# A change to a kernel

A Trainium2 kernel in raw Bass. Each change is traced through the code before it is run; then its result is given, and at the end why.

## The inputs

From the reference program:

~~~python
D_MODEL = 2048
BATCH = 1
SEQ = 256
DEPTH = 1
HEAD_DIM = 128
N_ATT_HEADS = 8
N_KV_GROUPS = 2
HEADS_PER_GROUP = N_ATT_HEADS // N_KV_GROUPS
ATT_WIDTH = N_ATT_HEADS * HEAD_DIM
KV_WIDTH = N_KV_GROUPS * HEAD_DIM
N_CONV_GROUPS = 8
CONV_WIDTH = N_CONV_GROUPS * HEAD_DIM
MIX_WIDTH = ATT_WIDTH + CONV_WIDTH
N_MIX_GROUPS = N_ATT_HEADS + N_CONV_GROUPS
N_BRANCH = 3
CMP_BLOCK = 32
CMP_STRIDE = 16
CMP_HIDDEN = 512
SLC_BLOCK = 64
N_SELECT = 16
WINDOW = 512
Q_BLOCK = 128
CONV_K = 3
PEER_HEADS = 8
N_KEYS = 128
N_EXPERTS = N_KEYS * N_KEYS
PEER_QDIM = 256
PEER_HALF = PEER_QDIM // 2
PEER_TOPK = 16
TOKEN_CHUNK = 128
ALPHA = (2.0 * DEPTH) ** 0.25
BETA = (8.0 * DEPTH) ** -0.25
LN_EPS = 1e-5
RMS_EPS = 1e-6
NEG_INF = -1e30
FORCE_BONUS = 1e4
SPLIT_SIZES = (ATT_WIDTH, KV_WIDTH, KV_WIDTH, KV_WIDTH, KV_WIDTH, KV_WIDTH, KV_WIDTH,
               N_ATT_HEADS * N_BRANCH, CONV_WIDTH, CONV_WIDTH, CONV_WIDTH)
IN_WIDTH = sum(SPLIT_SIZES)
def setup_inputs(seed: int = 0) -> dict:
    key = jax.random.key(seed)
    ks = jax.random.split(key, 24)
    L, D = DEPTH, D_MODEL
    nrm = lambda k, shape, sc: jax.random.normal(k, shape, jnp.float32) * sc
    col_scale = np.concatenate([
        np.ones(ATT_WIDTH), np.ones(KV_WIDTH), np.full(KV_WIDTH, BETA), np.ones(KV_WIDTH),
        np.full(KV_WIDTH, BETA), np.ones(KV_WIDTH), np.full(KV_WIDTH, BETA),
        np.ones(N_ATT_HEADS * N_BRANCH), np.full(CONV_WIDTH, BETA), np.ones(CONV_WIDTH),
        np.ones(CONV_WIDTH)]).astype(np.float32)
    return {
        'x': nrm(ks[0], (BATCH, SEQ, D), 1.0),
        'w_in': nrm(ks[1], (L, D, IN_WIDTH), D ** -0.5) * jnp.asarray(col_scale),
        'cmp_k_pos': nrm(ks[2], (L, CMP_BLOCK, HEAD_DIM), 0.1),
        'cmp_k_w1': nrm(ks[3], (L, CMP_BLOCK * HEAD_DIM, CMP_HIDDEN), (CMP_BLOCK * HEAD_DIM) ** -0.5),
        'cmp_k_b1': nrm(ks[4], (L, CMP_HIDDEN), 0.01),
        'cmp_k_w2': nrm(ks[5], (L, CMP_HIDDEN, HEAD_DIM), CMP_HIDDEN ** -0.5),
        'cmp_v_pos': nrm(ks[6], (L, CMP_BLOCK, HEAD_DIM), 0.1),
        'cmp_v_w1': nrm(ks[7], (L, CMP_BLOCK * HEAD_DIM, CMP_HIDDEN), (CMP_BLOCK * HEAD_DIM) ** -0.5),
        'cmp_v_b1': nrm(ks[8], (L, CMP_HIDDEN), 0.01),
        'cmp_v_w2': nrm(ks[9], (L, CMP_HIDDEN, HEAD_DIM), CMP_HIDDEN ** -0.5),
        'conv_w': nrm(ks[10], (L, CONV_K, CONV_WIDTH), 0.5),
        'head_norm_g': 1.0 + nrm(ks[11], (L, MIX_WIDTH), 0.02),
        'w_out': nrm(ks[12], (L, MIX_WIDTH, D), BETA * MIX_WIDTH ** -0.5),
        'ln1_g': 1.0 + nrm(ks[13], (L, D), 0.02),
        'ln1_b': nrm(ks[14], (L, D), 0.01),
        'w_query': nrm(ks[15], (L, D, PEER_HEADS * PEER_QDIM), D ** -0.5),
        'sub_keys': nrm(ks[16], (L, PEER_HEADS, 2, N_KEYS, PEER_HALF), PEER_HALF ** -0.5),
        'expert_u': nrm(ks[17], (L, N_EXPERTS, D), D ** -0.5),
        'expert_v': nrm(ks[18], (L, N_EXPERTS, D), BETA),
        'ln2_g': 1.0 + nrm(ks[19], (L, D), 0.02),
        'ln2_b': nrm(ks[20], (L, D), 0.01),
    }
def setup_inputs(seed=0):
    import zlib
    import numpy as np
    out = dict(_drawn_inputs(seed))
    spreads = {}
    factors = {'cmp_k_pos': 3.051, 'cmp_k_b1': 31.207, 'cmp_v_b1': 2.96, 'ln2_g': 8.508, 'ln2_b': 16.746}
    for name, (base, spread) in spreads.items():
        noise = np.random.default_rng([zlib.crc32(name.encode()), seed]).standard_normal(out[name].shape)
        drawn = base * np.exp(spread * noise) if base else spread * noise
        out[name] = __import__('jax').numpy.asarray(drawn.astype(out[name].dtype))
    for name, factor in factors.items():
        out[name] = (out[name] * factor).astype(out[name].dtype)
    return out
~~~

## The kernel

This version passes the check below. Parts that the changes do not touch are left out, as marked.

~~~python
import concourse.bass as bass
from concourse import mybir
F32 = mybir.dt.float32
F32R = mybir.dt.float32r
BF16 = mybir.dt.bfloat16
U32 = mybir.dt.uint32
ALU = mybir.AluOpType
ACT = mybir.ActivationFunctionType
AX = mybir.AxisListType
P = 128
D = 2048
SEQ = 256
KC = D // P
HD = 128
NH, NG = 8, 2
# ... lines 16 to 23 left out
NCMP = (SEQ - 32) // 16 + 1
# ... lines 25 to 29 left out
HALF = ET // 2
ALPHA = 2.0 ** 0.25
# ... lines 32 to 36 left out
S_KV = 0
# ... lines 38 to 40 left out
S_OUT = S_GRP + NG * GRP_SLOTS
S_Q = S_OUT + 64
S_U = S_Q + 64
S_V = S_U + 4 * ET
def build(nc, x, w_in, cmp_k_pos, cmp_k_w1, cmp_k_b1, cmp_k_w2, cmp_v_pos, cmp_v_w1, cmp_v_b1, cmp_v_w2,
# ... lines 46 to 48 left out
    out_v = out[0].rearrange("(t p) d -> p t d", p=P)
# ... lines 50 to 67 left out
    K = 1024
    o_act = top[0]
    act_hi = at("act_hi", [P, KC, SEQ], F32R)
    act_lo = at("act_lo", [P, KC, SEQ], F32R)
# ... lines 72 to 77 left out
    coef = at("coef", [P, ET, SEQ], F32)
    oc = o_ring + 16 * K
    end_coef = oc + 128 * K
    xh = at("xh", [P, 2, D], F32, oc + 16 * K)
    mix_hi = at("mix_hi", [P, KC, SEQ], F32R, oc + 32 * K)
    mix_lo = at("mix_lo", [P, KC, SEQ], F32R, oc + 48 * K)
    pos = [oc + 64 * K]
    def tmp(name, shape, dt=F32):
        n = 4
        for s in shape[1:]:
            n *= s
        t = at(name, shape, dt, pos[0])
        pos[0] += (n + 31) // 32 * 32
        assert pos[0] <= oc + 112 * K, name
        return t
    kT = tmp("kT", [P, 2, SEQ])
    v_sb = tmp("v_sb", [P, 2, 2, HD])
    o_qT = pos[0]
    qT = tmp("qT", [P, R, SEQ])
# ... lines 97 to 106 left out
    cu = tmp("cu", [P, 2, SEQ + 2])
# ... lines 108 to 120 left out
    norm_g = tmp("norm_g", [P, 2, 4])
    kc_g = tmp("kc_g", [P, 16])
    vc_g = tmp("vc_g", [16, HD])
    ones = tmp("ones", [P, P])
    onerow = tmp("onerow", [1, 32])
# ... lines 126 to 132 stand in the diff
    c_sb = tmp("c_sb", [P, 2, SEQ])
    cv = tmp("cv", [P, 2, SEQ])
    y_sb = tmp("y_sb", [P, 8, SEQ])
    sq = tmp("sq", [P, 8, SEQ])
    assert pos[0] <= oc + 116 * K
# ... lines 138 to 147 left out
    ln_g = at("ln_g", [P, D], F32, oc + 112 * K)
    ln_b = at("ln_b", [P, D], F32, oc + 120 * K)
    skeys = at("skeys", [P, 16, P], F32, oc + 32 * K)
    skT = at("skT", [P, 16, P], F32, oc + 40 * K)
    qp = at("qp", [P, 2, 2, SEQ], F32, oc + 48 * K)
# ... lines 153 to 176 left out
    g_rest = rtmp("g_rest", [P, SEQ])
# ... lines 178 to 180 left out
    res = at("res", [P, 2, D], F32, o_act)
    c_hi = at("c_hi", [P, 4, SEQ], F32R, o_act + 16 * K)
    c_lo = at("c_lo", [P, 4, SEQ], F32R, o_act + 20 * K)
    l2st = at("l2st", [P, 2, 4, 6], F32, o_act + 24 * K)
    l2mv = at("l2mv", [P, 2, 2], F32, o_act + 25 * K)
    l2rs = at("l2rs", [P, 2], F32, o_act + 25 * K + 64)
    eps2 = at("eps2", [P, 1], F32, o_act + 25 * K + 128)
    ln2g_sb = at("ln2g_sb", [P, D], F32, oc)
    ln2b_sb = at("ln2b_sb", [P, D], F32, oc + 8 * K)
    ident = at("ident", [P, P], F32)
# ... lines 191 to 197 left out
    bank = [nc.alloc_psum_tensor(f"bank{i}", [P, 512], F32) for i in range(8)]
# ... lines 199 to 207 left out
    S = {n: nc.alloc_semaphore(n) for n in names}
    s_w = [nc.alloc_semaphore(f"s_w{i}") for i in range(4)]
    s_x = [nc.alloc_semaphore(f"s_x{i}") for i in range(4)]
# ... lines 211 to 213 left out
    def bview(i, *shape):
        n = 1
        for s in shape:
            n *= s
        names_ = "abc"[:len(shape)]
        if len(shape) == 1:
            return bank[i][:, 0:n]
        return bank[i][:, 0:n].rearrange("p (%s) -> p %s" % (" ".join(names_), " ".join(names_)),
                                         **dict(zip(names_, shape)))
# ... lines 223 to 225 left out
    def _(sp):
        for q in range(4):
            sp.dma_start(xh[:, :, 512 * q:512 * q + 512], x_v[:, :, 512 * q:512 * q + 512]).then_inc(s_x[q], 16)
        def load_w(c, src, after):
            if after is not None:
                sp.wait_ge(S["lo_done"], after)
# ... lines 232 to 237 left out
        with sp.Fori(0, NG) as g:
            for t in range(10):
                for hh in range(2):
                    c = 2 * t + hh
                    after = S_GRP + GRP_SLOTS * g + 4 * (c - 3) if c >= 4 else 4 + 4 * c + (S_GRP + GRP_SLOTS - 16) * g
                    if t < 2:
                        sp.wait_ge(S["lo_done"], after)
                        for b in range(2):
                            src = kv_v[t, bass.ds(g, 1), b].rearrange("g p k c -> p k (g c)")
                            sp.dma_start(w_ring[:, c % 4, :, 128 * b:128 * b + 128],
                                         src[:, 8 * hh:8 * hh + 8, :]).then_inc(s_w[c % 4], 16)
                        continue
                    col = (0, 256, C0, U0, B0, C0 + 256, U0 + 256, B0 + 256)[t - 2] + 512 * g
                    load_w(c, win_v[:, 8 * hh:8 * hh + 8, bass.ds(col, 256)], after)
        for s0, view in ((S_OUT, wout_v), (S_Q, wq_v)):
            with sp.Fori(0, 4) as j:
                for c in range(4):
                    t, hh = divmod(c, 2)
                    load_w(c, view[:, 8 * hh:8 * hh + 8, bass.ds(512 * j + 256 * t, 256)],
                           s0 + 16 * j + 4 * (c - 3))
        def load_u(t, r):
            sp.dma_start(u_ring[:, r, :], eu_v[bass.ds(t, 1)].rearrange("t p d -> p (t d)")).then_inc(s_u[r], 16)
        for r in range(2):
            sp.wait_ge(S["lo_done"], S_U - 8 + 4 * r)
            load_u(r, r)
        with sp.Fori(1, ET // 2) as j:
            for r in range(2):
                sp.wait_ge(S["u_tr"], 8 * j + 4 * r - 4)
                load_u(2 * j + r, r)
        def load_v(ps, i, r):
            sp.dma_start(v_ring[:, r, :, :],
                         ev_v[bass.ds(32 * (ps // 2) + 2 * i + r, 1), ps % 2].rearrange("q p e d -> p (q e) d")
                         ).then_inc(s_v[r], 16)
        for r in range(2):
            sp.wait_ge(S["u_tr"], 4 * ET - 4 + 4 * r)
            load_v(0, 0, r)
        sp.wait_ge(S["slot_used"], S_V)
        sp.dma_start(res[:, :, :], h_v).then_inc(S["s_res"], 16)
        for ps in range(4):
            if ps == 3:
                sp.wait_ge(S["slot_used"], S_V + 2 * 128)
                for row, src in ((ln2g_sb, ln2_g), (ln2b_sb, ln2_b)):
                    sp.dma_start(row[:, :], src.partition_broadcast(P).rearrange("p a d -> p (a d)")
                                 ).then_inc(S["s_ln2row"], 16)
            with sp.Fori(1 if ps == 0 else 0, 16) as i:
# ... lines 283 to 292 stand in the diff
        pool.drain()
        nc.gpsimd.affine_select(out=ident[:, :], in_=ident[:, :], compare_op=ALU.not_equal, fill=1.0,
                                base=0, pattern=[[-1, P]], channel_multiplier=1).then_inc(S["s_ident"], 1)
        for c in range(4):
            pool.dma_start(w1_ring[:, c, :, :], w1_v[0][:, 4 * c:4 * c + 4, :]).then_inc(s_w1[c], 16)
# ... lines 298 to 313 left out
        nc.gpsimd.tensor_scalar(distc[:, :, :], distc[:, :, :], -15.5, None, ALU.add)
# ... lines 315 to 326 left out
            pool.wait_ge(S["lo_done"], S_CMP + 4 * (i - 3))
            pool.dma_start(w1_ring[:, i % 4, :, :], w1_v[i // 8][:, 4 * (i % 8):4 * (i % 8) + 4, :]
                           ).then_inc(s_w1[i % 4], 16)
        pool.wait_ge(S["lo_done"], S_CMP + 64)
        pool.dma_start(ln_g[:, :], ln1_g.partition_broadcast(P).rearrange("p a d -> p (a d)")).then_inc(S["s_lnrow"], 16)
# ... lines 332 to 338 stand in the diff
            pool.wait_ge(S["equal_ready"], n + 1)
            gate = tok_g[:, :, bass.ds(4 * n - 256 * half, 4)].unsqueeze(3).to_broadcast([P, 3, 4, HALF])
            nc.gpsimd.tensor_tensor(hotA[:, b, :, :, :], oneA[:, b, :, :].unsqueeze(1).to_broadcast([P, 3, 4, HALF]),
                                    gate, ALU.mult).then_inc(S["hot_ready"], 1)
        for half in range(2):
            with pool.Fori(0, 32) as j:
# ... lines 345 to 347 left out
    def _(pe):
        def tile(kind, acc, s, lo=0, hi=8):
            for c in range(lo, hi):
                pe.wait_ge(S["lo_done"], s + c + 1)
                r = c % 4
                for kk in range(2):
                    k = 2 * c + kk
                    for b in range(2):
                        o = bank[acc][:, 256 * b:256 * b + 256]
                        half = slice(128 * b, 128 * b + 128)
                        if kind == "T":
                            w = slice(256 * kk + 128 * b, 256 * kk + 128 * b + 128)
                            pairs = ((w_hi[:, r, w], act_hi[:, k, :]), (w_hi[:, r, w], act_lo[:, k, :]),
                                     (w_lo[:, r, w], act_hi[:, k, :]))
                        else:
                            a_hi, a_lo = (act_hi, act_lo) if kind == "V" else (mix_hi, mix_lo)
                            w = slice(256 * kk, 256 * kk + 256)
                            pairs = ((a_hi[:, k, half], w_hi[:, r, w]), (a_hi[:, k, half], w_lo[:, r, w]),
                                     (a_lo[:, k, half], w_hi[:, r, w]))
                        for n, (st, mv) in enumerate(pairs):
# ... lines 368 to 395 stand in the diff
            for k in range(KC):
                o = bank[3][:, 32 * t:32 * t + 24]
                nc.tensor.matmul(o, act_hi[:, k, tk], gw_hi[:, k, :], start=(k == 0), stop=False)
                nc.tensor.matmul(o, act_hi[:, k, tk], gw_lo[:, k, :], start=False, stop=False)
                ins = nc.tensor.matmul(o, act_lo[:, k, tk], gw_hi[:, k, :], start=False, stop=(k == KC - 1))
        ins.then_inc(S["gate_mm"], 1)
# ... lines 402 to 416 left out
        for kv in range(2):
            for m in range(4):
                o = bank[5][:, 128 * kv + 32 * m:128 * kv + 32 * m + 30]
                ins = nc.tensor.transpose(o, hid[0:30, kv, 128 * m:128 * m + 128], ident[0:30, 0:30])
        ins.then_inc(S["hidT_mm"], 1)
# ... lines 422 to 425 left out
        for g in range(NG):
            for m in range(4):
                ins = nc.tensor.matmul(bank[7][0:NCMP, 128 * g:128 * g + 128], hidT[:, 1, m, 15 * g:15 * g + 15],
                                       w2[:, 1, m, :], start=(m == 0), stop=(m == 3))
        ins.then_inc(S["cmp_mm"], 1)
        pe.wait_ge(S["cmp_ok"], 1)
        pe.wait_ge(S["gate_sig"], 1)
        with pe.Fori(0, NG) as g:
            s = S_GRP + GRP_SLOTS * g
            def score(r):
# ... lines 436 to 441 left out
                for t in range(2):
                    ins = nc.tensor.matmul(bank[3][:, 256 + 16 * t:272 + 16 * t], qT[:, r, 128 * t:128 * t + 128],
                                           kc_g[:, :], start=True, stop=True)
                ins.then_inc(S["qk_done"], 1)
            def transpose_probs(r):
# ... lines 447 to 453 left out
                for t in range(2):
                    ins = nc.tensor.transpose(bank[5][0:16, 256 + 128 * t:384 + 128 * t], scc[:, t, :], ident[:, :])
                ins.then_inc(S["pt_done"], 1)
            def attend(r):
# ... lines 458 to 465 left out
                for t, parts in ((0, parts0), (1, parts1)):
                    for n, (vv, pp) in enumerate(parts):
                        ins = nc.tensor.matmul(bank[6][:, 128 * t:128 * t + 128], vv, pp,
                                               start=(n == 0), stop=(n == len(parts) - 1))
                ins.then_inc(S["o_done"], 1)
            pe.wait_ge(S["acc_dve"], 4 * g + 1)
            tile("T", 0, s)
            pe.wait_ge(S["acc_dve"], 4 * g + 2)
            tile("V", 1, s + 8)
            pe.wait_ge(S["acc_act"], 6 * g + 1)
            tile("T", 0, s + 16)
            pe.wait_ge(S["acc_act"], 6 * g + 2)
            tile("T", 1, s + 24)
            pe.wait_ge(S["acc_act"], 6 * g + 3)
            pe.wait_ge(S["grp_ready"], g + 1)
            score(0)
            tile("T", 0, s + 32)
            transpose_probs(0)
            score(1)
            pe.wait_ge(S["acc_act"], 6 * g + 4)
            tile("T", 1, s + 40)
# ... lines 487 to 489 left out
            pe.wait_ge(S["acc_act"], 6 * g + 5)
            tile("T", 0, s + 48)
# ... lines 492 to 494 left out
            pe.wait_ge(S["acc_dve"], 4 * g + 3)
            tile("T", 1, s + 56)
            attend(2)
            transpose_probs(3)
            pe.wait_ge(S["acc_dve"], 4 * g + 4)
            tile("T", 0, s + 64)
            attend(3)
            pe.wait_ge(S["acc_act"], 6 * g + 6)
            tile("T", 1, s + 72, 0, 4)
# ... lines 504 to 510 left out
            tile("T", 1, s + 72, 4, 8)
            mean_square(3)
        pe.wait_ge(S["mix_ready"], 2 * NG - 1)
        with pe.Fori(0, 4) as j:
            for t in range(2):
                pe.wait_ge(S["acc_dve"], 1 + 4 * NG + 2 * j + t)
                tile("M", t, S_OUT + 16 * j + 8 * t, 0, 7)
                pe.wait_ge(S["mix_ready"], 2 * NG)
                tile("M", t, S_OUT + 16 * j + 8 * t, 7, 8)
        pe.wait_ge(S["s_skeys"], 16)
        for n in range(4):
            if n >= 2:
                pe.wait_ge(S["sk_ok"], n - 1)
# ... lines 524 to 534 stand in the diff
                for c in range(2):
                    ins = nc.tensor.matmul(bank[2 + b][:, 256 * t + 128 * c:256 * t + 128 * c + 128],
                                           qp[:, b, c, 128 * t:128 * t + 128],
# ... lines 538 to 552 stand in the diff
            for i in range(4):
                col = 512 * k + 128 * i
                ins = nc.tensor.transpose(bank[4 + k][:, 128 * i:128 * i + 128],
                                          u_ring[:, slot, col:col + 128], ident[:, :])
            ins.then_inc(S["u_tr"], 1)
        def gate_tokens(n, b, q0, q1):
# ... lines 559 to 562 left out
            for q in range(q0, q1):
                for part in range(3):
                    ins = nc.tensor.matmul(bank[2 + b][:, HALF * q:HALF * q + HALF], oneB[:, b, q, :],
                                           hotA[:, b, part, q, :], start=(part == 0), stop=(part == 2))
            if q1 == 4:
                ins.then_inc(S["hot_used"], 1)
        def u_body(i, gated, last):
            for c in range(16):
                tt, k = divmod(c, 4)
                if not (last and c >= 13):
# ... lines 573 to 575 left out
                if k == 0 and not (isinstance(i, int) and 4 * i + tt < 2):
                    pe.wait_ge(S["gelu_done"], 4 * i + tt - 1)
                for n in range(4):
                    dk = 4 * k + n
                    o = bank[tt % 2][:, 0:SEQ]
                    wh, wl = w_hi[:, k, 128 * n:128 * n + 128], w_lo[:, k, 128 * n:128 * n + 128]
                    nc.tensor.matmul(o, wh, act_hi[:, dk, :], start=(dk == 0), stop=False)
                    nc.tensor.matmul(o, wh, act_lo[:, dk, :], start=False, stop=False)
                    ins = nc.tensor.matmul(o, wl, act_hi[:, dk, :], start=False, stop=(dk == KC - 1))
                ins.then_inc(S["slot_used"], 1)
                if gated and c % 4 < 2:
# ... lines 587 to 592 stand in the diff
        pe.wait_ge(S["picks_ok"], 1)
        for n in range(6):
            a, t = divmod(n, 2)
            ins = nc.tensor.transpose(bank[2 + n // 4][:, 128 * (n % 4):128 * (n % 4) + 128],
                                      picks_t[:, a, t, :, :].rearrange("p h k -> p (h k)"), ident[:, :])
        ins.then_inc(S["tok_mm"], 1)
        pe.wait_ge(S["tok_ok"], 1)
        u_body(16, True, False)
        with pe.Fori(17, 31) as i:
            u_body(i, True, False)
        u_body(31, True, True)
        def v_body(ps, i, first, last):
            b0 = (4, 4, 0, 4)[ps]
            for c in range(8):
                tt, jc = divmod(c, 2)
                r = c % 4
                pe.wait_ge(S["lo_done"], S_V + 128 * ps + 8 * i + c + 1)
                if jc == 0:
                    pe.wait_ge(S["c_lo_ok"], 64 * ps + 4 * i + tt + 1)
                for t in range(2):
                    o = bank[b0 + 2 * t + jc][:, :]
                    tk = slice(128 * t, 128 * t + 128)
                    nc.tensor.matmul(o, c_hi[:, tt, tk], w_hi[:, r, :], start=first and tt == 0, stop=False)
                    nc.tensor.matmul(o, c_hi[:, tt, tk], w_lo[:, r, :], start=False, stop=False)
                    ins = nc.tensor.matmul(o, c_lo[:, tt, tk], w_hi[:, r, :], start=False,
                                           stop=last and tt == 3)
                ins.then_inc(S["slot_used"], 1)
# ... lines 620 to 623 left out
        for ps in range(4):
# ... lines 625 to 629 left out
            with pe.Fori(1, 15) as i:
# ... lines 631 to 633 left out
    def _(act):
# ... lines 635 to 648 left out
        def hi_w(s, c, n):
            for q in range(c, c + n):
                if q % 4 == 0:
                    act.wait_ge(s_w[(q // 4) % 4], s_count(s, q))
                if not (isinstance(s, int) and s + q < 4):
                    act.wait_ge(S["slot_used"], s + q - 3)
                src = w_ring[:, (q // 4) % 4, 2 * (q % 4):2 * (q % 4) + 2, :].rearrange("p k c -> p (k c)")
                nc.scalar.activation(w_hi[:, q % 4, :], src, ACT.Copy).then_inc(S["hi_done"], 1)
        def s_count(s, q):
# ... lines 658 to 670 stand in the diff
        for kv in range(2):
            act.wait_ge(S["blk_raw"], kv + 1)
            nc.scalar.activation(blk_hi[:, kv, :, :], blk[:, :, :], ACT.Copy).then_inc(S["blk_hi_ok"], 1)
        def hi_cmp(q0, q1):
            for q in range(q0, q1):
# ... lines 676 to 678 left out
                nc.scalar.activation(w_hi[:, q % 4, :], w1_ring[:, (q // 4) % 4, q % 4, :], ACT.Copy
# ... lines 680 to 691 left out
        hi_w(S_GRP, 0, 4)
        hidden(1)
        with act.Fori(0, NG) as g:
            s = S_GRP + GRP_SLOTS * g
            def expo(r, c):
# ... lines 697 to 700 left out
                hi_w(s, c, 1)
# ... lines 702 to 704 left out
                hi_w(s, c + 1, 1)
                for t in range(2):
                    ins = nc.scalar.activation(scc[:, t, 0:NCMP], scc[:, t, 0:NCMP], ACT.Exp,
                                               bias=nmx[:, 4 + t:5 + t], accum_out=sums[:, 4 + t:5 + t])
                ins.then_inc(S["exps"], 1)
                hi_w(s, c + 2, 1)
            def probs_out(r):
                act.wait_ge(S["pt_done"], R * g + r + 1)
                nc.scalar.activation(pT1[:, :, :, :].rearrange("p b c t -> p (b c t)"), bank[4][:, :], ACT.Copy
                                     ).then_inc(S["pt_act"], 1)
            def att_out(r):
                act.wait_ge(S["o_done"], R * g + r + 1)
                nc.scalar.activation(y_sb[:, r, :], bank[6][:, 0:SEQ], ACT.Copy).then_inc(S["y_att"], 1)
            def tile_out(dst, src, end, scale=1.0):
                act.wait_ge(S["slot_used"], s + end)
                nc.scalar.activation(dst, src, ACT.Copy, scale=scale).then_inc(S["acc_act"], 1)
# ... lines 721 to 741 left out
            hi_w(s, 63, 5)
            tile_out(c_sb[:, :, :], bview(1, 2, SEQ), 64)
            att_out(2)
            probs_out(3)
            hi_w(s, 68, 8)
# ... lines 747 to 751 left out
            def inverse_rms(n0, n1):
                for n in range(n0, n1):
                    act.wait_ge(S["norm_mm"], 4 * g + n + 1)
                    nc.scalar.activation(sq[:, 2 * n:2 * n + 2, :], bview(2 + n, 2, SEQ), ACT.Ln, bias=eps[:, 0:1])
                act.drain()
                for n in range(n0, n1):
                    nc.scalar.activation(sq[:, 2 * n:2 * n + 2, :], sq[:, 2 * n:2 * n + 2, :], ACT.Exp, scale=-0.5
                                         ).then_inc(S["rms_ok"], 1)
            def mix_part(k, n0, n1):
                act.wait_ge(S["mixf_ready"], 2 * g + k + 1)
                if n0 == 0:
                    nc.scalar.activation(mix_hi[:, bass.ds(R * g, R), :], y_sb[:, 0:4, :], ACT.Copy)
                    n0 = 2
                w = 2 * (n1 - n0)
                nc.scalar.activation(mix_hi[:, bass.ds(R * g + NH + 2 * n0 - 4, w), :],
                                     y_sb[:, 2 * n0:2 * n1, :], ACT.Copy).then_inc(S["mix_hi_ok"], 1)
# ... lines 768 to 771 left out
            hi_w(s, 76, 3)
            inverse_rms(0, 3)
            hi_w(s, 79, 2)
            mix_part(0, 0, 3)
            hi_w(s, 81, 3)
# ... lines 777 to 780 left out
        with act.Fori(0, 4) as j:
            hi_w(S_OUT + 16 * j, 4, 16)
        act.wait_ge(S["var_ok"], 1)
        nc.scalar.activation(lnrs[:, :], lnmv[:, :, 1], ACT.Sqrt, bias=eps[:, 1:2]).then_inc(S["std_ok"], 1)
        for n in range(4):
# ... lines 786 to 792 stand in the diff
        def score_out(h, b):
# ... lines 794 to 810 stand in the diff
            act.wait_ge(S["u_tr"], 16 * i + c + 1)
            act.wait_ge(S["slot_used"], S_U + 16 * i + c - 3)
            nc.scalar.activation(w_hi[:, c % 4, :], bank[4 + c % 4][:, :], ACT.Copy).then_inc(S["hi_done"], 1)
        def u_body(i, last):
            for tt in range(4):
                for c in range(4 * tt + 3, 4 * tt + 7):
                    if not (last and c >= 16):
                        hi_u(i, c)
                act.wait_ge(S["slot_used"], S_U + 16 * i + 4 * tt + 4)
                nc.scalar.activation(coef[:, bass.ds(4 * i + tt, 1), :].rearrange("p a t -> p (a t)"),
                                     bank[tt % 2][:, 0:SEQ], ACT.Gelu_apprx_tanh).then_inc(S["gelu_done"], 1)
# ... lines 822 to 827 stand in the diff
        nc.scalar.activation(picks[:, 2, :, :], picks[:, 2, :, :], ACT.Exp).then_inc(S["picks_exp"], 1)
        with act.Fori(16, 31) as i:
            u_body(i, False)
        u_body(31, True)
        def hi_v(ps, i, c):
# ... lines 833 to 835 left out
            tt, jc = divmod(c, 2)
            nc.scalar.activation(w_hi[:, c % 4, :], v_ring[:, tt // 2, tt % 2, 512 * jc:512 * jc + 512],
                                 ACT.Copy).then_inc(S["hi_done"], 1)
        def hi_c(ps, i, tt):
            m = 64 * ps + 4 * i + tt
            if not (isinstance(m, int) and m < 4):
                act.wait_ge(S["slot_used"], S_V + 2 * m - 6)
            nc.scalar.activation(c_hi[:, tt, :],
                                 coef[:, bass.ds(64 * (ps // 2) + 4 * i + tt, 1), :].rearrange("p a t -> p (a t)"),
                                 ACT.Copy).then_inc(S["c_hi_ok"], 1)
        def v_body(ps, i):
            for tt in range(4):
                first = tt == 0 and isinstance(i, int)
                if not first:
                    hi_c(ps, i, tt)
                for jc in range(2):
                    hi_v(ps, i, 2 * tt + jc)
                if first:
                    act.wait_ge(S["g_mul"], 64 * (ps // 2 + 1))
                    hi_c(ps, i, tt)
        for ps in range(4):
            v_body(ps, 0)
            with act.Fori(1, 16) as i:
                v_body(ps, i)
        act.wait_ge(S["var2_ok"], 1)
        nc.scalar.activation(l2rs[:, :], l2mv[:, :, 1], ACT.Sqrt, bias=eps2[:, 0:1]).then_inc(S["std2_ok"], 1)
    @block.vector
    def _(dve):
        V = nc.vector
        def lo_w(s, c, n):
            for q in range(c, c + n):
                dve.wait_ge(S["hi_done"], s + q + 1)
# ... lines 868 to 880 stand in the diff
        V.tensor_tensor(gw_lo[:, :, :], gw[:, :, :], gw_hi[:, :, :].bitcast(F32), ALU.subtract
                        ).then_inc(S["gw_ready"], 1)
        dve.drain()
        def blocks(kv):
            dve.wait_ge(S["slot_used"], S_KV + 8 * (kv + 1))
            for g in range(NG):
                for hh in range(2):
                    src = bank[kv][:, 256 * g + 16 * hh:256 * g + 16 * hh + 240].rearrange("p (n s) -> p s n", s=16)
                    add = params[:, 40 + 32 * kv + 16 * hh:56 + 32 * kv + 16 * hh].unsqueeze(2).to_broadcast([P, 16, NCMP])
                    V.tensor_tensor(blk[:, 16 * hh:16 * hh + 16, 15 * g:15 * g + 15], src, add, ALU.add)
            dve.drain().then_inc(S["blk_raw"], 1)
            dve.drain().then_inc(S["acc_dve"], 1)
        def blocks_lo(kv):
            dve.wait_ge(S["blk_hi_ok"], kv + 1)
            V.tensor_tensor(blk_lo[:, kv, :, :], blk[:, :, :], blk_hi[:, kv, :, :].bitcast(F32), ALU.subtract
                            ).then_inc(S["blk_ready"], 1)
            dve.drain()
        def lo_cmp(q0, q1):
            for q in range(q0, q1):
                dve.wait_ge(S["hi_done"], S_CMP + q + 1)
                V.tensor_tensor(w_lo[:, q % 4, :], w1_ring[:, (q // 4) % 4, q % 4, :],
                                w_hi[:, q % 4, :].bitcast(F32), ALU.subtract).then_inc(S["lo_done"], 1)
        lo_w(S_KV, 8, 4)
        blocks(0)
        lo_w(S_KV, 12, 4)
# ... lines 906 to 913 left out
        lo_w(S_GRP, 0, 4)
# ... lines 915 to 922 left out
        with dve.Fori(0, NG) as g:
# ... lines 924 to 926 left out
            V.tensor_copy(nslope_g[:, :], nslope[:, bass.ds(R * g, R)])
# ... lines 928 to 931 left out
            V.tensor_copy(vc_g[0:NCMP, :], squeeze1(vc_all[0:NCMP, bass.ds(g, 1), :])).then_inc(S["grp_ready"], 1)
            def bias(r):
# ... lines 934 to 947 left out
                V.tensor_scalar(nmx[:, :], mx[:, :], -1.0, None, ALU.mult).then_inc(S["biased"], 1)
# ... lines 949 to 965 left out
            def conv_in(b, end):
                dve.wait_ge(S["slot_used"], s + end)
                dve.wait_ge(S["acc_act"], 6 * g + 5 + (b == 0))
                V.tensor_tensor(cu[:, :, 2:SEQ + 2], bview(b, 2, SEQ), c_sb[:, :, :], ALU.mult
                                ).then_inc(S["acc_dve"], 1)
# ... lines 971 to 979 left out
            def conv_out(pair, b, end):
                dve.wait_ge(S["slot_used"], s + end)
                V.tensor_tensor(y_sb[:, 4 + 2 * pair:6 + 2 * pair, :], bview(b, 2, SEQ), cv[:, :, :], ALU.mult)
                dve.drain().then_inc(S["acc_dve"], 1)
# ... lines 984 to 1005 left out
            lo_w(s, 61, 1)
            conv_tap(0, 1)
            lo_w(s, 62, 1)
            scale(3)
            lo_w(s, 63, 1)
            conv_tap(0, 2)
            conv_out(0, 0, 56)
            lo_w(s, 64, 4)
            probs_out(3)
            lo_w(s, 68, 8)
            conv_in(0, 72)
            lo_w(s, 76, 1)
            conv_tap(1, 0)
            lo_w(s, 77, 1)
            conv_tap(1, 1)
            conv_tap(1, 2)
            lo_w(s, 78, 1)
            def normed(k, n0, n1):
                for n in range(n0, n1):
                    dve.wait_ge(S["rms_ok"], 4 * g + n + 1)
                    for b in range(2 * n, 2 * n + 2):
                        ins = V.scalar_tensor_tensor(y_sb[:, b, :], y_sb[:, b, :], norm_g[:, b // 4, b % 4:b % 4 + 1],
                                                     sq[:, b, :], ALU.mult, ALU.mult)
                ins.then_inc(S["mixf_ready"], 1)
            def mix_part(k, n0, n1):
                dve.wait_ge(S["mix_hi_ok"], 2 * g + k + 1)
                if n0 == 0:
                    V.tensor_tensor(mix_lo[:, bass.ds(R * g, R), :], y_sb[:, 0:4, :],
                                    mix_hi[:, bass.ds(R * g, R), :].bitcast(F32), ALU.subtract)
                    n0 = 2
                w = 2 * (n1 - n0)
                blocks_ = bass.ds(R * g + NH + 2 * n0 - 4, w)
                V.tensor_tensor(mix_lo[:, blocks_, :], y_sb[:, 2 * n0:2 * n1, :],
                                mix_hi[:, blocks_, :].bitcast(F32), ALU.subtract).then_inc(S["mix_ready"], 1)
            normed(0, 0, 3)
            lo_w(s, 79, 2)
            mix_part(0, 0, 3)
            lo_w(s, 81, 3)
# ... lines 1044 to 1046 left out
        with dve.Fori(0, 4) as j:
            s = S_OUT + 16 * j
            for t in range(2):
                lo_w(s, 8 * t + 4, 8)
                dve.wait_ge(S["slot_used"], s + 8 * t + 8)
# ... lines 1052 to 1081 stand in the diff
            for q in range(c, c + n):
                dve.wait_ge(S["hi_done"], S_U + 16 * i + q + 1)
                V.tensor_tensor(w_lo[:, q % 4, :], bank[4 + q % 4][:, :], w_hi[:, q % 4, :].bitcast(F32),
                                ALU.subtract).then_inc(S["lo_done"], 1)
        def top16(val, idx, src, other):
# ... lines 1087 to 1094 left out
        dve.wait_ge(S["score_ok"], 8)
        V.tensor_copy(iota16[:, :], iota[:, 0:16])
        with dve.Fori(0, 16) as i:
            lo_u(i, 0, 2)
            V.tensor_copy(rs[:, :, :], scores[:, bass.ds(i, 1), :, :].rearrange("p a c n -> p (a c) n"))
# ... lines 1100 to 1107 left out
            V.tensor_tensor(cand[:, :, :], t_val[:, 0, :].unsqueeze(2).to_broadcast([P, 16, 16]),
                            t_val[:, 1, :].unsqueeze(1).to_broadcast([P, 16, 16]), ALU.add)
# ... lines 1110 to 1148 left out
        V.tensor_tensor(picks[:, 2, :, :], picks[:, 2, :, :], psum_k[:, :].unsqueeze(2).to_broadcast([P, 16, TOPK]),
                        ALU.subtract).then_inc(S["picks_raw"], 1)
# ... lines 1151 to 1163 left out
        V.tensor_copy(g_rest[:, :], bank[3][:, 0:SEQ]).then_inc(S["tok_ok"], 1)
# ... lines 1165 to 1171 left out
        def equal(n, b, half):
            if not (isinstance(n, int) and n < 2):
                dve.wait_ge(S["hot_used"], n - 1)
            tok = bass.ds(4 * n - 256 * half, 4)
# ... lines 1176 to 1181 left out
        def gate_mul(n, b, half):
            dve.wait_ge(S["hot_used"], n + 1)
            view = coef[:, HALF * half:HALF * half + HALF, bass.ds(4 * n - 256 * half, 4)].rearrange("p k t -> p t k")
            V.tensor_tensor(view, view, bview(2 + b, 4, HALF), ALU.mult).then_inc(S["g_mul"], 1)
        dve.wait_ge(S["gelu_done"], HALF)
        def u_gated(i, done, last):
            n = 4 * i - 64
            for c in range(16):
                if c >= done:
                    lo_u(i, c, 1)
                if c % 4 == 2 and not (last and c == 14):
# ... lines 1193 to 1198 left out
        with dve.Fori(17, 31) as i:
            u_gated(i, 0, False)
        u_gated(31, 0, True)
        def lo_c(ps, i, tt):
            dve.wait_ge(S["c_hi_ok"], 64 * ps + 4 * i + tt + 1)
            tile_c = coef[:, bass.ds(64 * (ps // 2) + 4 * i + tt, 1), :].rearrange("p a t -> p (a t)")
            V.tensor_tensor(c_lo[:, tt, :], tile_c, c_hi[:, tt, :].bitcast(F32), ALU.subtract
                            ).then_inc(S["c_lo_ok"], 1)
        def v_body(ps, i):
            n = 64 + 32 * ps + 2 * i
            for c in range(8):
                tt, jc = divmod(c, 2)
                if jc == 0 and not (c == 0 and isinstance(i, int)):
                    lo_c(ps, i, tt)
                dve.wait_ge(S["hi_done"], S_V + 128 * ps + 8 * i + c + 1)
                V.tensor_tensor(w_lo[:, c % 4, :], v_ring[:, tt // 2, tt % 2, 512 * jc:512 * jc + 512],
                                w_hi[:, c % 4, :].bitcast(F32), ALU.subtract).then_inc(S["lo_done"], 1)
                if c == 1 and isinstance(i, int):
                    lo_c(ps, i, 0)
                if ps < 2 and c in (1, 5) and not (ps == 1 and isinstance(i, int) and i == 15 and c == 5):
                    equal(n + c // 4 + 1, (c // 4 + 1) % 2, 1)
                if ps < 2 and c in (4, 7):
# ... lines 1221 to 1228 stand in the diff
                    if ps < 2:
                        ins = V.scalar_tensor_tensor(cols, cols, ALPHA, acc, ALU.mult, ALU.add)
# ... lines 1231 to 1236 stand in the diff
            v_body(0, i)
        dve.wait_ge(S["s_res"], 16)
        add_pass(0)
        for ps in range(1, 4):
# ... lines 1241 to 1246 stand in the diff
                v_body(ps, 0)
                with dve.Fori(1, 15) as i:
                    v_body(ps, i)
# ... lines 1250 to 1257 stand in the diff
        'expert_v', 'ln2_g', 'ln2_b']
def kernel(**inputs):
    import numpy as _np
    import concourse.bacc as _bacc
    from concourse import mybir as _mybir
# ... lines 1263 to 1269 left out
    out = nc.dram_tensor("out_0_dram", (1, SEQ, D), _mybir.dt.float32, kind="ExternalOutput").ap()
# ... lines 1271 to 1273 left out
~~~

## The check

Each version is built for the chip and then run in the instruction-level simulator with its race detector on. The run must end, and the outputs must be finite and agree with the reference within bounds. A version can fail by a data race, a semaphore race, a deadlock, NaN or inf, wrong values, a read of memory that it has not written, or a refusal by the build. The simulator fills memory that was never written with NaN and refuses most reads of bytes that still belong to an earlier tile. The race detector takes semaphore waits and drains, with what follows from them, as order. Queue order serves between TensorE's matmuls and transposes, except in the row-tile case below; on another engine it does not order a compute instruction's write after an earlier compute instruction's read, whatever the distance. It also counts as data races, when nothing orders them, two engines on one PSUM bank and 32-partition quadrant, reads included; two matmuls from different row tiles of one tiling mode into one bank and quadrant; and two Pool instructions in which different Q7 cores both read or both write the same 16 partitions, the cores being counted from each operand's start partition. A wait on an engine's compute instruction covers its earlier compute instructions. Most reads of SBUF or PSUM bytes last written under another tensor's name are refused, padding included.

## Change 1, to the kernel above

~~~diff
--- before.py
+++ after.py
@@ -126,7 +126,7 @@
     eps = tmp("eps", [P, 2])
     b1row = tmp("b1row", [1, 2, CHID])
     gsig = tmp("gsig", [P, 2, 3 * NH])
-    lnst = tmp("lnst", [P, 2, 4, 6])
+    lnst = tmp("lnst", [P, 2, 8, 6])
     lnmv = tmp("lnmv", [P, 2, 2])
     lnrs = tmp("lnrs", [P, 2])
     assert pos[0] <= oc + 96 * K, pos[0] - oc
@@ -283,10 +283,10 @@
                 for r in range(2):
                     sp.wait_ge(S["lo_done"], S_V + 128 * ps + 8 * i + 4 * r - 4)
                     load_v(ps, i, r)
-        for t in range(2):
-            sp.wait_ge(S["final_ok"], t + 1)
-            sp.dma_start(out_v[:, t, :], res[:, t, :]).then_inc(S["s_out"], 16)
-        sp.wait_ge(S["s_out"], 32)
+        for q in range(4):
+            sp.wait_ge(S["final_ok"], q + 1)
+            sp.dma_start(out_v[:, :, 512 * q:512 * q + 512], res[:, :, 512 * q:512 * q + 512]).then_inc(S["s_out"], 16)
+        sp.wait_ge(S["s_out"], 64)
     @block.gpsimd
     def _(pool):
         nc.gpsimd.memset(ident[:, :], 0.0)
@@ -332,7 +332,7 @@
         pool.dma_start(ln_b[:, :], ln1_b.partition_broadcast(P).rearrange("p a d -> p (a d)")).then_inc(S["s_lnrow"], 16)
         pool.wait_ge(S["slot_used"], S_Q)
         pool.dma_start(skeys[:, :, :], sub_keys[0].rearrange("h c n d -> n (h c) d")).then_inc(S["s_skeys"], 16)
-        pool.wait_ge(S["ln1_done"], 2)
+        pool.wait_ge(S["ln1_done"], 4)
         pool.dma_start(h_v, xh[:, :, :]).then_inc(S["s_hspill"], 16)
         pool.wait_ge(S["s_hspill"], 16)
         def weigh(half, n, b):
@@ -368,28 +368,32 @@
                             ins = nc.tensor.matmul(o, st, mv, start=(k == 0 and b == 0 and n == 0),
                                                    stop=(k == KC - 1 and n == 2), skip_group_check=True)
                 ins.then_inc(S["slot_used"], 1)
-        def transpose_act(n0):
-            for u in range(8):
-                n = n0 + u
-                if u % 2 == 0 and n0 == 0:
-                    pe.wait_ge(s_x[u // 2], 16)
-                if u % 2 == 0 and n0:
-                    pe.wait_ge(S["ln1_done"], 2)
-                if n >= 4:
-                    pe.wait_ge(S["tr_lo"], n - 3)
-                for kk in range(2):
-                    for t in range(2):
-                        col = 128 * (2 * u + kk)
-                        ins = nc.tensor.transpose(bank[4 + u % 4][:, 256 * kk + 128 * t:256 * kk + 128 * t + 128],
-                                                  xh[:, t, col:col + 128], ident[:, :])
-                ins.then_inc(S["tr_done"], 1)
+        def transpose_unit(n0, u):
+            if u % 2 == 0 and n0 == 0:
+                pe.wait_ge(s_x[u // 2], 16)
+            if u % 2 == 0 and n0:
+                pe.wait_ge(S["ln1_done"], u // 2 + 1)
+            if n0 + u >= 4:
+                pe.wait_ge(S["tr_lo"], n0 + u - 3)
+            for kk in range(2):
+                for t in range(2):
+                    col = 128 * (2 * u + kk)
+                    ins = nc.tensor.transpose(bank[4 + u % 4][:, 256 * kk + 128 * t:256 * kk + 128 * t + 128],
+                                              xh[:, t, col:col + 128], ident[:, :])
+            ins.then_inc(S["tr_done"], 1)
+        def first_tile(n0, s):
+            transpose_unit(n0, 0)
+            transpose_unit(n0, 1)
+            for c in range(8):
+                if c + 2 < 8:
+                    transpose_unit(n0, c + 2)
+                pe.wait_ge(S["tr_lo"], n0 + c + 1)
+                tile("T", 0, s, c, c + 1)
         pe.wait_ge(S["s_ident"], 1)
-        transpose_act(0)
+        first_tile(0, S_KV)
         pe.wait_ge(S["s_small"], 16 * 7)
         nc.tensor.transpose(bank[2][:, 0:104], prow[0:104, :], ident[0:104, 0:104]).then_inc(S["params_T"], 1)
-        pe.wait_ge(S["tr_lo"], 8)
-        for t in range(2):
-            tile("T", t, S_KV + 8 * t)
+        tile("T", 1, S_KV + 8)
         pe.wait_ge(S["gw_ready"], 1)
         for t in range(2):
             tk = slice(128 * t, 128 * t + 128)
@@ -524,11 +528,9 @@
             for i in range(4):
                 ins = nc.tensor.transpose(bank[2 + n % 2][:, 128 * i:128 * i + 128], skeys[:, 4 * n + i, :], ident[:, :])
             ins.then_inc(S["sk_mm"], 1)
-        pe.wait_ge(S["ln1_done"], 2)
-        transpose_act(8)
-        pe.wait_ge(S["tr_lo"], 16)
+        pe.wait_ge(S["acc_dve"], 2 + 4 * NG + 8)
+        first_tile(8, S_Q)
         pe.wait_ge(S["sk_ok"], 4)
-        pe.wait_ge(S["acc_dve"], 2 + 4 * NG + 8)
         def scores_of(h, b):
             pe.wait_ge(S["acc_act"], 6 * NG + h + 1)
             for t in range(2):
@@ -538,15 +540,17 @@
                                            skT[:, bass.ds(2 * h + c, 1), :].rearrange("p a n -> p (a n)"),
                                            start=True, stop=True)
             ins.then_inc(S["score_mm"], 1)
-        with pe.Fori(0, 4) as j:
-            s = S_Q + 16 * j
-            pe.wait_ge(S["acc_act"], 6 * NG + 2 * j)
-            tile("T", 0, s)
-            tile("T", 1, s + 8, 0, 4)
+        def odd_tile(j):
+            tile("T", 1, S_Q + 16 * j + 8, 0, 4)
             scores_of(2 * j, 0)
-            tile("T", 1, s + 8, 4, 8)
-            scores_of(2 * j + 1, 1)
-        pe.wait_ge(S["score_ok"], 8)
+            tile("T", 1, S_Q + 16 * j + 8, 4, 8)
+        odd_tile(0)
+        with pe.Fori(1, 4) as j:
+            pe.wait_ge(S["acc_act"], 6 * NG + 2 * j - 1)
+            tile("T", 0, S_Q + 16 * j, 0, 2)
+            scores_of(2 * j - 1, 1)
+            tile("T", 0, S_Q + 16 * j, 2, 8)
+            odd_tile(j)
         def transpose_u(count, k, slot):
             if k == 0:
                 pe.wait_ge(s_u[slot], count)
@@ -587,6 +591,8 @@
                     gate_tokens(4 * i - 64 + c // 4, (c // 4) % 2, 2 * (c % 4), 2 * (c % 4) + 2)
         for k in range(3):
             transpose_u(16, k, 0)
+        scores_of(7, 1)
+        pe.wait_ge(S["score_ok"], 8)
         u_body(0, False, False)
         with pe.Fori(1, 16) as i:
             u_body(i, False, False)
@@ -658,13 +664,15 @@
             if s is S_KV:
                 return 32
             return 2 * (s - 64) + (q // 16 + 1) * 32
-        def transpose_hi(n0):
-            for u in range(8):
-                act.wait_ge(S["tr_done"], n0 + u + 1)
-                nc.scalar.activation(act_hi[:, 2 * u:2 * u + 2, :], bview(4 + u % 4, 2, SEQ), ACT.Copy
-                                     ).then_inc(S["tr_hi"], 1)
-        transpose_hi(0)
-        hi_w(S_KV, 0, 8)
+        def transpose_hi(n0, u):
+            act.wait_ge(S["tr_done"], n0 + u + 1)
+            nc.scalar.activation(act_hi[:, 2 * u:2 * u + 2, :], bview(4 + u % 4, 2, SEQ), ACT.Copy
+                                 ).then_inc(S["tr_hi"], 1)
+        for u in range(8):
+            transpose_hi(0, u)
+            if u >= 2:
+                hi_w(S_KV, u - 2, 1)
+        hi_w(S_KV, 6, 2)
         act.wait_ge(S["s_small"], 16 * 7)
         nc.scalar.activation(gw_hi[:, :, :], gw[:, :, :], ACT.Copy).then_inc(S["gw_hi_ok"], 1)
         hi_w(S_KV, 8, 8)
@@ -786,7 +794,10 @@
             act.wait_ge(S["sk_mm"], n + 1)
             nc.scalar.activation(skT[:, 4 * n:4 * n + 4, :].rearrange("p a n -> p (a n)"), bank[2 + n % 2][:, :],
                                  ACT.Copy).then_inc(S["sk_ok"], 1)
-        transpose_hi(8)
+        for u in range(8):
+            transpose_hi(8, u)
+            if u >= 4:
+                hi_w(S_Q, u, 1)
         def head_out(h, b, slots):
             act.wait_ge(S["slot_used"], slots)
             nc.scalar.activation(qp[:, b, :, :], bview(b, 2, SEQ), ACT.Copy).then_inc(S["acc_act"], 1)
@@ -794,17 +805,21 @@
             act.wait_ge(S["score_mm"], h + 1)
             nc.scalar.activation(scores[:, bass.ds(2 * h, 2), :, :], bview(2 + b, 2, 2, NKEY), ACT.Copy
                                  ).then_inc(S["score_ok"], 1)
+        def q_rest(j, last):
+            s = S_Q + 16 * j
+            hi_w(s, 8, 4)
+            head_out(2 * j, 0, s + 8)
+            hi_w(s, 12, 3)
+            score_out(2 * j, 0)
+            hi_w(s, 15, 1 if last else 5)
+            head_out(2 * j + 1, 1, s + 16)
+        q_rest(0, False)
         def q_body(j, last):
-            s = S_Q + 16 * j
-            hi_w(s, 4, 8)
-            head_out(2 * j, 0, s + 8)
-            hi_w(s, 12, 4)
-            score_out(2 * j, 0)
-            if not last:
-                hi_w(s, 16, 4)
-            head_out(2 * j + 1, 1, s + 16)
-            score_out(2 * j + 1, 1)
-        with act.Fori(0, 3) as j:
+            hi_w(S_Q + 16 * j, 4, 2)
+            score_out(2 * j - 1, 1)
+            hi_w(S_Q + 16 * j, 6, 2)
+            q_rest(j, last)
+        with act.Fori(1, 3) as j:
             q_body(j, False)
         q_body(3, True)
         def hi_u(i, c):
@@ -822,6 +837,7 @@
         act.wait_ge(S["s_hspill"], 16)
         for c in range(3):
             hi_u(0, c)
+        score_out(7, 1)
         with act.Fori(0, 16) as i:
             u_body(i, False)
         act.wait_ge(S["picks_raw"], 1)
@@ -868,13 +884,15 @@
                 src = w_ring[:, (q // 4) % 4, 2 * (q % 4):2 * (q % 4) + 2, :].rearrange("p k c -> p (k c)")
                 V.tensor_tensor(w_lo[:, q % 4, :], src, w_hi[:, q % 4, :].bitcast(F32), ALU.subtract
                                 ).then_inc(S["lo_done"], 1)
-        def transpose_lo(n0):
-            for u in range(8):
-                dve.wait_ge(S["tr_hi"], n0 + u + 1)
-                V.tensor_tensor(act_lo[:, 2 * u:2 * u + 2, :], bview(4 + u % 4, 2, SEQ),
-                                act_hi[:, 2 * u:2 * u + 2, :].bitcast(F32), ALU.subtract).then_inc(S["tr_lo"], 1)
-        transpose_lo(0)
-        lo_w(S_KV, 0, 8)
+        def transpose_lo(n0, u):
+            dve.wait_ge(S["tr_hi"], n0 + u + 1)
+            V.tensor_tensor(act_lo[:, 2 * u:2 * u + 2, :], bview(4 + u % 4, 2, SEQ),
+                            act_hi[:, 2 * u:2 * u + 2, :].bitcast(F32), ALU.subtract).then_inc(S["tr_lo"], 1)
+        for u in range(8):
+            transpose_lo(0, u)
+            if u >= 2:
+                lo_w(S_KV, u - 2, 1)
+        lo_w(S_KV, 6, 2)
         dve.wait_ge(S["params_T"], 1)
         V.tensor_copy(params[:, :], bank[2][:, 0:104]).then_inc(S["params_ok"], 1)
         dve.wait_ge(S["gw_hi_ok"], 1)
@@ -1052,30 +1070,40 @@
                 cols = xh[:, :, bass.ds(512 * j + 256 * t, 256)]
                 V.scalar_tensor_tensor(cols, cols, ALPHA, bview(t, 2, 256), ALU.mult, ALU.add
                                        ).then_inc(S["acc_dve"], 1)
-        def layer_norm(buf, st, mv, rs_, done_var, done_std, ready, g_row, b_row, row_sem, n_rows):
-            dve.drain()
-            for t in range(2):
-                for q in range(4):
-                    V.bn_stats(st[:, t, q, :], buf[:, t, 512 * q:512 * q + 512])
+                dve.drain()
+                for tt in range(2):
+                    V.bn_stats(lnst[:, tt, bass.ds(2 * j + t, 1), :].rearrange("p a s -> p (a s)"),
+                               xh[:, tt, bass.ds(512 * j + 256 * t, 256)])
+        def mean_rstd(st, mv, rs_, done_var, done_std):
             dve.drain()
             for t in range(2):
                 V.bn_aggr(mv[:, t, :], st[:, t, :, :])
             dve.drain().then_inc(done_var, 1)
             dve.wait_ge(done_std, 1)
             V.reciprocal(rs_[:, :], rs_[:, :])
-            dve.wait_ge(row_sem, n_rows)
-            dve.drain()
+            dve.drain()
+        def norm_cols(buf, mv, rs_, g_row, b_row, q, ready):
+            cols = slice(512 * q, 512 * q + 512)
             for t in range(2):
-                V.tensor_scalar(buf[:, t, :], buf[:, t, :], mv[:, t, 0:1], rs_[:, t:t + 1], ALU.subtract, ALU.mult)
+                V.scalar_tensor_tensor(buf[:, t, cols], buf[:, t, cols], mv[:, t, 0:1], g_row[:, cols],
+                                       ALU.subtract, ALU.mult)
             dve.drain()
             for t in range(2):
-                V.tensor_tensor(buf[:, t, :], buf[:, t, :], g_row[:, :], ALU.mult)
-            dve.drain()
-            for t in range(2):
-                V.tensor_tensor(buf[:, t, :], buf[:, t, :], b_row[:, :], ALU.add).then_inc(ready, 1)
-        layer_norm(xh, lnst, lnmv, lnrs, S["var_ok"], S["std_ok"], S["ln1_done"], ln_g, ln_b, S["s_lnrow"], 32)
-        transpose_lo(8)
-        with dve.Fori(0, 3) as j:
+                ins = V.scalar_tensor_tensor(buf[:, t, cols], buf[:, t, cols], rs_[:, t:t + 1], b_row[:, cols],
+                                             ALU.mult, ALU.add)
+            ins.then_inc(ready, 1)
+        mean_rstd(lnst, lnmv, lnrs, S["var_ok"], S["std_ok"])
+        dve.wait_ge(S["s_lnrow"], 32)
+        norm_cols(xh, lnmv, lnrs, ln_g, ln_b, 0, S["ln1_done"])
+        norm_cols(xh, lnmv, lnrs, ln_g, ln_b, 1, S["ln1_done"])
+        for u in range(8):
+            transpose_lo(8, u)
+            if u >= 4:
+                lo_w(S_Q, u, 1)
+            if u in (1, 3):
+                norm_cols(xh, lnmv, lnrs, ln_g, ln_b, 2 + u // 2, S["ln1_done"])
+        lo_w(S_Q, 8, 12)
+        with dve.Fori(1, 3) as j:
             lo_w(S_Q + 16 * j, 4, 16)
         lo_w(S_Q + 48, 4, 12)
         def lo_u(i, c, n):
@@ -1221,8 +1249,8 @@
                     gate_mul(n + c // 7, c // 7, 1)
         def add_pass(ps):
             dve.wait_ge(S["slot_used"], S_V + 128 * (ps + 1))
-            for t in range(2):
-                for jc in range(2):
+            for jc in range(2):
+                for t in range(2):
                     col = 1024 * (ps % 2) + 512 * jc
                     cols = res[:, t, col:col + 512]
                     acc = bank[(4, 4, 0, 4)[ps] + 2 * t + jc][:, :]
@@ -1231,6 +1259,9 @@
                     else:
                         ins = V.tensor_tensor(cols, cols, acc, ALU.add)
             ins.then_inc(S["pass_read"], 1)
+        def stats(q):
+            for t in range(2):
+                V.bn_stats(l2st[:, t, q, :], res[:, t, 512 * q:512 * q + 512])
         equal(64, 0, 1)
         v_body(0, 0)
         with dve.Fori(1, 16) as i:
@@ -1241,6 +1272,10 @@
             if ps > 1:
                 v_body(ps, 0)
                 add_pass(ps - 1)
+                if ps == 3:
+                    dve.drain()
+                    stats(0)
+                    stats(1)
                 with dve.Fori(1, 16) as i:
                     v_body(ps, i)
             else:
@@ -1250,8 +1285,13 @@
                 v_body(ps, 15)
         V.memset(eps2[:, :], LN_EPS)
         add_pass(3)
-        layer_norm(res, l2st, l2mv, l2rs, S["var2_ok"], S["std2_ok"], S["final_ok"], ln2g_sb, ln2b_sb,
-                   S["s_ln2row"], 32)
+        dve.drain()
+        stats(2)
+        stats(3)
+        mean_rstd(l2st, l2mv, l2rs, S["var2_ok"], S["std2_ok"])
+        dve.wait_ge(S["s_ln2row"], 32)
+        for q in range(4):
+            norm_cols(res, l2mv, l2rs, ln2g_sb, ln2b_sb, q, S["final_ok"])
     block_cm.__exit__(None, None, None)
 _INS = ['x', 'w_in', 'cmp_k_pos', 'cmp_k_w1', 'cmp_k_b1', 'cmp_k_w2', 'cmp_v_pos', 'cmp_v_w1', 'cmp_v_b1',
         'cmp_v_w2', 'conv_w', 'head_norm_g', 'w_out', 'ln1_g', 'ln1_b', 'w_query', 'sub_keys', 'expert_u',
~~~

### Trace

1. The hunks, in order.
 - `lnst` grows from 4 to 8 statistics groups, and its successors shift.
 - SP stores `res` in four column quarters, `final_ok` 1..4, `s_out` 64.
 - Pool waits `ln1_done` 4.
 - PE: `first_tile` interleaves transposes (banks 4-7) with tile 0 (bank 0). The Q phase is re-pipelined over `acc_act`, `score_mm`, `qp` and banks 0-3. `scores_of(7, 1)` moves behind three u transposes.
 - ACT: `transpose_hi` interleaved with `hi_w`; `q_rest`, `q_body`, and a late `score_out(7, 1)`.
 - DVE: `transpose_lo` interleaved with `lo_w`; statistics inside the out loop; `mean_rstd` and `norm_cols`; `add_pass` order; `stats` on `l2st`.

2. Space. `lnst` goes from 192 to 384 bytes per partition, so growth is 192 bytes. After the printed assert come `c_sb` 2K, `cv` 2K, `y_sb` 8K and `sq` 8K, 20K in all, under `tmp`'s own limit of 112K. The total before them includes omitted lines and cannot be formed. A small risk stays open.

3. First tile at `n0=0`. PE runs units 0 and 1, then for c=0 unit 2, `tr_lo >= 1`, and tile c=0 waiting `lo_done >= 1`. ACT converts units 0, 1, 2 and then slot 0; DVE does the same. Unit 2 precedes tile c=0 on PE, so no cycle. At c=2, unit 4 needs `tr_lo >= 1`, and slot 2 follows unit 4 on ACT. At c=4 PE has issued unit 6, and ACT's `hi_w(S_KV, 4, 1)` at u=6 needs `slot_used >= 1`, met by c=0. At c=5 unit 7 is issued, and slot 5 needs `slot_used >= 2`. Slots 6 and 7 follow through `hi_w(S_KV, 6, 2)`. All eight are covered once.

4. Does tile c read unwritten activations? Tile c uses k=2c and 2c+1, and unit c writes `act_hi[:, 2*u:2*u + 2, :]`. The wait `S["tr_lo"], n0 + c + 1` covers it, because `tr_lo` follows `tr_hi`. Tile 1 comes after `tr_lo >= 8`. Transposes in between go to banks 4-7, so bank 0's accumulation bits are untouched; the Trainium skill's PSUM page limits clearing to the written bank.

5. Do `s_small` and `gw_ready` make a loop? PE's parameter transpose now follows tile 0. DVE waits `params_T` only after `lo_w(S_KV, 6, 2)`, all that tile 0 needs. Tile 1 waits for slots 8 on; slots 8 to 11 follow on ACT and DVE without waiting for it, and slots 12 to 15 wait only for its step four slots earlier (`slot_used >= q-3`). No cycle.

6. Statistics in the out loop. `scalar_tensor_tensor` writes 256 columns, `dve.drain()` follows, then `bn_stats` reads those columns for both tokens. Index `2*j+t` runs 0..7 and fills all eight groups of equal size. `mean_rstd` drains before `bn_aggr`. Later writes of `xh` therefore follow the reads.

7. `norm_cols` computes (x-mean)*g, drains, then times rstd plus b: the same function. Each call makes one increment, on the second instruction of its last pair, and a wait on it covers the t=0 one. `ln1_done` ends at 4, agreeing with Pool's wait and PE's 1..4. `mean_rstd` drains after the reciprocal. `s_lnrow >= 32` precedes the first use of `ln_g` and `ln_b`.

8. First tile at `n0=8`. PE waits `acc_dve >= 2+8+8 = 18`; the increments are 2 from `blocks`, 8 from groups and 8 from the out loop, so exactly 18. Bank 0 is free from DVE. ACT's last group reads were covered by `acc_act` 12, waited in group 1. Units 0-1 need `ln1_done` 1 and units 2-3 need 2, both before DVE's loop. Unit 4, at c=2, needs 3, which DVE raises after `transpose_lo(8, 1)`; that needs only unit 1. Unit 6, at c=4, needs 4, raised after unit 3's subtraction. PE transposed unit 3 at c=1. Tile c=4 needs slot 4: ACT writes it after unit 4 with `slot_used >= S_Q+1`. Unit 7 is issued at c=5, after tile c=4, which needs nothing from unit 7. The chain closes.

9. Can DVE's `norm_cols` 2 or 3 hit columns PE is transposing? Units 0-3 read columns 0..1023, and quarters 2 and 3 are 1024..2047. Disjoint.

10. Slots of Q. The out loop leaves S_Q 0..3 done. ACT: 4..7 in the loop, then `q_rest(0)` does 8..11, 12..14, 15..19. Each `q_body` does 4,5 then 6,7 then the rest; the last stops at 15. DVE: 4..7, `lo_w(S_Q, 8, 12)` to 19, j=1,2 with 4..19, then 4..15. The counts agree.

11. Banks 0 and 1 in the Q loop. For j=1, tile 0 waits `acc_act >= 13`, head 0 copied out of bank 0. `scores_of(1, 1)` waits 14, head 1 copied out of bank 1, before `odd_tile(1)`. For j=3 the waits are 17 and 18. ACT's head 1 copy waits `slot_used >= S_Q+16`, already produced by `odd_tile(0)`, so no cycle. Tile 0's slots 0..3 were converted by `hi_w(s, 15, 5)` before that head copy.

12. Are `qp` and banks 2-3 reused too early? `head_out(2j+1, 1)` overwrites `qp[:, 1]` after ACT's `score_out(2j-1, 1)`, which waited `score_mm >= 2j`, so the old reader is finished. `head_out(2j, 0)` follows `score_out(2j-2, 0)` likewise. `scores_of(h)` waits head h's copy, which is behind `score_out(h-2)` on ACT, so the bank was read. For h=0, `sk_ok >= 4` covers banks 2 and 3. Closed.

13. The tail. PE issues `transpose_u` k=0..2, then `scores_of(7, 1)` waiting `acc_act >= 20`, then `score_ok >= 8`. ACT does head 7 first, three `hi_u(0, c)` needing `u_tr` 1..3, then `score_out(7, 1)`. DVE waits `score_ok` 8 before `lo_u`. No cycle. The u transposes use banks 4-6, read out since `tr_lo >= 16`. Banks 0-1 are free at `u_body(0)`. Could `scores` land on live layer-norm bytes? Its address is omitted, but its first write follows `tr_lo` 16, behind `norm_cols` 3 on DVE.

14. Final norm. Passes 0 and 2 touch columns 0..1023, 1 and 3 the rest. After `add_pass(2)` and a drain, `stats(0)` and `stats(1)` read finished values; `add_pass(3)` changes only the other half. A drain precedes `stats(2)` and `stats(3)`. `l2st` sits at `o_act + 24K`, beyond `c_lo`'s end at 24K; its old `act_lo` readers are behind `slot_used`. `eps2` is written before the drain that raises `var2_ok`. Stores wait `final_ok` q+1, and 4 x 16 = 64.

15. Operand checks: all new DVE operands are SBUF at full partitions, and the `[P, 1]` scalars are fp32. Integer arguments in `bass.ds` already occur, as in `load_v(0, 0, r)`.

16. The riskiest new access is the delayed odd-head score against `qp[:, 1]` and bank 3; the `acc_act >= 6*NG + h + 1` wait in `scores_of`, together with ACT's `score_out(2 * j - 1, 1)` before `q_rest`, closes it. No fault is found; the only open point is 192 bytes against an unseen total. The forecast is a pass.

Verdict before the run: it passes the check (chance of passing: 88 in 100).

### Result

The version passed the check.

## Why change 1 passed

A near version deadlocked:

~~~text
DeadlockException: Deadlock detected!
simulate(): machine quiescent with 58 timeline(s) still parked — deadlock:
  core 0 I-10671: parked on SemWait { wait: SyncWait { sync_type: semaphore, id: 130, ant_name: Some("lo_done"), wait_mode: sem_ge_reg, wait_value: None, wait_reg: Some("SP_tmp_175") }, receive_overhead_ns: 0 }
  core 0 I-6517: parked on SemWait { wait: SyncWait { sync_type: semaphore, id: 110, ant_name: Some("tr_done"), wait_mode: sem_ge_imm, wait_value: Some(4), wait_reg: None }, receive_overhead_ns: 8 }
[cut]
~~~

From that version to this one:

~~~diff
--- before.py
+++ after.py
@@ -671,7 +671,7 @@
         for u in range(8):
             transpose_hi(0, u)
-            if u >= 3:
-                hi_w(S_KV, u - 3, 1)
-        hi_w(S_KV, 5, 3)
+            if u >= 2:
+                hi_w(S_KV, u - 2, 1)
+        hi_w(S_KV, 6, 2)
         act.wait_ge(S["s_small"], 16 * 7)
         nc.scalar.activation(gw_hi[:, :, :], gw[:, :, :], ACT.Copy).then_inc(S["gw_hi_ok"], 1)
@@ -891,7 +891,7 @@
         for u in range(8):
             transpose_lo(0, u)
-            if u >= 3:
-                lo_w(S_KV, u - 3, 1)
-        lo_w(S_KV, 5, 3)
+            if u >= 2:
+                lo_w(S_KV, u - 2, 1)
+        lo_w(S_KV, 6, 2)
         dve.wait_ge(S["params_T"], 1)
         V.tensor_copy(params[:, :], bank[2][:, 0:104]).then_inc(S["params_ok"], 1)
~~~

The place most exposed to a break is the first projection tile. PE now issues only three transpose units before it needs a weight slot: `transpose_unit(n0, 0)`, `transpose_unit(n0, 1)`, and unit 2 through `if c + 2 < 8` at c=0. It then issues `tile("T", 0, s, c, c + 1)`, which waits `lo_done >= 1`. Unit 3 is issued only at c=1, behind that tile.

ACT and DVE must therefore deliver slot 0 after unit 2 at the latest. `if u >= 2: hi_w(S_KV, u - 2, 1)` and its `lo_w` twin do exactly that.

The near version had `u >= 3`. ACT reached `transpose_hi(0, 3)` before slot 0 and waited `tr_done >= 4`, while PE had raised it only to 3. This is the printed wait of I-6517: `tr_done`, value 4. The cycle is ACT on unit 3, PE's unit 3 behind tile c=0, the tile on `lo_done`, and that on ACT's slot 0. DVE's line closes the same cycle alone, since `transpose_lo(0, 3)` needs `tr_hi >= 4` (not run alone). I-10671, SP's register wait on `lo_done`, is likely a consequence.

The rule comes from the code: each engine's stream stops at its wait. The second use, at `n0 = 8`, is safe from this cycle because the out loop has already converted Q slots 0 to 3, and from u=4 on ACT and DVE convert slot u right after unit u (`hi_w(S_Q, u, 1)` and its `lo_w` twin).

The trace in hindsight. The forecast was right. Step 3 decided it: "ACT converts units 0, 1, 2 and then slot 0" and "Unit 2 precedes tile c=0 on PE" are the facts that matter; the near version breaks the first and leaves the second. 

Step 9 is incomplete. During quarter 3's write PE may also be transposing units 4 and 5, columns 1024 to 1535; quarter 3 is 1536 to 2047, so the result stands.

Step 2's total and the address of `scores` in step 13 rested on left-out lines. The pass settles that the 192 added bytes fit and that the check finds no clash there. It settles nothing about the chip.

To carry over. When one engine's transposes are interleaved with the matmuls that use them, count how many units it issues before its first wait on a weight slot. The engines that convert both must deliver that slot without needing a later unit.
